# A change to a kernel

A Trainium2 kernel in raw Bass. Each change is traced through the code before it is run; then its result is given, and at the end why.

## The inputs

From the reference program:

~~~python
D_MODEL = 1024
BATCH = 1
SEQ = 256
DEPTH = 4
N_MIXERS = 3
HEAD_DIM = 64
RMS_EPS = 1e-6
NSA_HEADS = 16
NSA_GROUPS = 4
NSA_REP = NSA_HEADS // NSA_GROUPS
NSA_KV = NSA_GROUPS * HEAD_DIM
CMP_BLOCK = 32
CMP_STRIDE = 16
CMP_HIDDEN = 256
SLC_BLOCK = 64
SLC_TOPK = 16
WINDOW = 512
WIN_QBLOCK = 128
NSA_Q_CHUNK = 64
NSA_IN = NSA_HEADS * HEAD_DIM + 6 * NSA_KV + 3 * NSA_HEADS
NSA_SPLITS = [NSA_HEADS * HEAD_DIM + i * NSA_KV for i in range(7)]
MOBA_HEADS = 16
MOBA_BLOCK = 256
MOBA_TOPK = 3
MOBA_Q_CHUNK = 32
CONV_WIDTH = 3
D_FF = -(-8 * D_MODEL // (3 * 256)) * 256
DEPTH_2 = 2
MEM_LEN = 256
N_MIXERS_2 = 2
N_LAYERS_A = (DEPTH_2 + 1) // 2
N_LAYERS_B = DEPTH_2 // 2
MEM_HEADS = 4
MEM_HEAD_DIM = 128
MEM_W = MEM_HEADS * MEM_HEAD_DIM
CHUNK = 128
A_WIDTH = D_MODEL
A_GROUPS = 8
A_GROUP_DIM = A_WIDTH // A_GROUPS
MLA_HEADS = 8
Q_LORA = 512
KV_LORA = 256
NOPE_DIM = 128
ROPE_DIM = 64
V_DIM = 128
QK_DIM = NOPE_DIM + ROPE_DIM
ROPE_BASE = 10000.0
Q_BLOCK = 128
def setup_inputs(seed=0):
    out = dict(first_inputs(seed))
    for name, value in second_inputs(seed + 1).items():
        if name != "x":
            out[name + "_2"] = value
    return out
def setup_inputs(seed=0):
    import zlib
    import numpy as np
    out = dict(_drawn_inputs(seed))
    spreads = {}
    factors = {'mem_norm_g_2': 3.344,
     'mem_qn_g_2': 4.887,
     'mem_kn_g_2': 3.466,
     'a_ln_b_2': 2.711,
     'b_q_norm_g_2': 3.79,
     'b_qn_g_2': 3.256,
     'b_kn_g_2': 5.362,
     'moe_b_group_2': 3.065,
     'moe_b_expert_2': 3.12}
    for name, (base, spread) in spreads.items():
        noise = np.random.default_rng([zlib.crc32(name.encode()), seed]).standard_normal(out[name].shape)
        drawn = base * np.exp(spread * noise) if base else spread * noise
        out[name] = __import__('jax').numpy.asarray(drawn.astype(out[name].dtype))
    for name, factor in factors.items():
        out[name] = (out[name] * factor).astype(out[name].dtype)
    return out
~~~

## The kernel

This version passes the check below. Parts that the changes do not touch are left out, as marked.

~~~python
import math
from contextlib import ExitStack
import concourse.bass as bass
import numpy as np
from concourse import mybir
from concourse.alu_op_type import AluOpType as ALU
F32 = mybir.dt.float32
F32R = mybir.dt.float32r
BF16 = mybir.dt.bfloat16
I32 = mybir.dt.int32
ACT = mybir.ActivationFunctionType
AX = mybir.AxisListType.X
P = 128
T = 2
S = T * P
D = 1024
KD = D // P
PIECE = 2048
# ... lines 19 to 25 left out
HD = 64
NSA_G, NSA_R = 4, 4
NCMP = 16
MEM_H, MEM_D = 4, 128
MLA_H, NOPE, ROPE, VD = 8, 128, 64, 128
# ... lines 31 to 33 left out
WHOLE = 4
PER_TILE = (N_EXPERT - WHOLE) // 4
# ... lines 36 to 43 left out
        self.at = 0
        self.readers = [[]] * 4
# ... lines 46 to 48 left out
        self.chunk = self.act_z = self.dve_z = 0
        self.chunk_free = []
# ... lines 51 to 71 left out
def build(nc, a, out):
    ctx = ExitStack()
    with ctx:
        def sb(name, shape, dt=F32):
            return ctx.enter_context(nc.sbuf_tensor(name, shape, dt))
        def sem(name):
            return ctx.enter_context(nc.semaphore(name))
        bank = [ctx.enter_context(nc.psum_tensor(f"bank{i}", [P, 512], F32)) for i in range(8)]
# ... lines 80 to 85 left out
        side = sb("side", [P, T, 2048])
# ... lines 87 to 95 left out
        def over_tile(name, shape, at, dt=F32R):
# ... lines 97 to 121 left out
        mem = z[:, :, D:2 * D]
# ... lines 123 to 131 left out
        freq = sb("freq", [P, ROPE // 2])
        rows = z[:, 0, 2 * D:2 * D + 2 * P].rearrange("p (a b) -> p a b", a=2)
        gT = sb("gT", [P, P])
        rT = sb("rT", [P, P])
        final_gain = side[:, 0, D:2 * D]
        ln_gain = side[:, 1, 0:D]
        ln_bias = side[:, 1, D:2 * D]
# ... lines 139 to 145 stand in the diff
        wsT = kT[:, 0:4, :].rearrange("p a b -> p (a b)").rearrange("p (g s) -> p g s", g=8)
        w2k = sb("w2k", [P, 2, 2, HD])
        w2v = sb("w2v", [P, 2, HD])
# ... lines 149 to 160 left out
        blk = side[:, :, 0:D].rearrange("p i (j c) -> p i j c", c=P)
        hid = side[:, 0, 0:FF]
        hidden_x = side[:, 0, 1024:1024 + FF]
        hidden_w = side[:, 0, 1024 + FF:1024 + 2 * FF]
# ... lines 165 to 167 left out
        hk = side[:, 0, FF:FF + P].rearrange("p (k c) -> p k c", k=2)
        hv = sb("hv", [P, 2, NSA_G, NSA_R, 32])
        vbd = mqT[:, :, :].rearrange("p g (r d) -> p g r d", r=NSA_R)
        pc = side[:, 1, 0:D].rearrange("p (t g r c) -> p t g r c", t=T, g=NSA_G, r=NSA_R)
        pcT = side[:, 1, D:2 * D].rearrange("p (t g s) -> p t g s", t=T, g=NSA_G)
# ... lines 173 to 210 left out
        gN2 = sb("gN2", [P, 2, KD])
        lg = sb("lg", [P, T, 36])
# ... lines 213 to 219 stand in the diff
        piece_loaded = [sem(f"piece_loaded{i}") for i in range(RING + 1)]
        head_made = sem("head_made")
        tail_made = sem("tail_made")
        piece_used = sem("piece_used")
        act_z_read = sem("act_z_read")
        dve_z_read = sem("dve_z_read")
        fill_ready = sem("fill_ready")
        act_fill_read = sem("act_fill_read")
        dve_fill_read = sem("dve_fill_read")
        split_head = sem("split_head")
        split_tail = sem("split_tail")
# ... lines 231 to 263 left out
        gains_ready = sem("gains_ready")
        router_heads = sem("router_heads")
        router_split = sem("router_split")
# ... lines 267 to 273 stand in the diff
        blocks_head = sem("blocks_head")
        blocks_tail = sem("blocks_tail")
        hidden_copied = sem("hidden_copied")
        hidden_cubed = sem("hidden_cubed")
        hidden_exp = sem("hidden_exp")
        hidden_done = sem("hidden_done")
# ... lines 280 to 286 stand in the diff
        cmp_kv_copied = sem("cmp_kv_copied")
        cmp_shifted = sem("cmp_shifted")
# ... lines 289 to 341 left out
        def over(ap, shape, *at):
            for k in at:
                ap = ap.unsqueeze(k)
            return ap.broadcast_to(shape)
        def walk(e):
            e["setup"]()
            mem_src = lambda t, k: mem[:, t, k * P:(k + 1) * P]
            e["prep"](mem_src, KD, G_MEM, "mem")
            e["stats"](lambda t: mem[:, t, :], D)
            e["gemm_in"](a["w_mem_kv_2"], 0, KD, [(0, 512)], lambda t, c, w: z[:, t, 1536 + c:1536 + c + w])
            e["gemm_in"](a["w_mem_kv_2"], 0, KD, [(512, 512)], lambda t, c, w: mv[:, t, c - 512:c - 512 + w])
            for i in range(4):
# ... lines 354 to 356 left out
                zdst = lambda t, c, w: z[:, t, c:c + w]
                qdst = lambda t, c, w: zdst(t, c, w).rearrange("p (r g d) -> p g r d", r=NSA_R, g=2)
                e["prep"](h_src, KD, G_MIX + 8 * i, "x" if i == 0 else "h")
# ... lines 360 to 366 stand in the diff
                    if i == 0:
                        e["norm_memory_keys"]()
                    e["nsa_blocks"](j)
                    e["gemm_in"](w_in, 0, KD, [(512, 512)], qdst, between=lambda: e["nsa_split"](j))
                    if i == 0:
                        e["memory_keys"]()
                    e["nsa_compress"](j)
                    e["gemm_in"](w_in, 0, KD, [(1536, 358)], zdst, between=lambda: e["nsa_gelu"](j))
                    e["nsa_queries"](j)
                    e["gemm_in"](w_in, 0, KD, [(1894, 358)], zdst)
                    e["nsa_hidden"](j)
# ... lines 378 to 383 stand in the diff
                    e["moba_flips"](0)
                    e["gemm_in"](a["moba_w_in"][0], 0, KD, [(2048, 512)], zdst)
                    e["moba_flips"](1)
                    e["moba"](a["moba_w_in"][0], (2560, 512), zdst)
                    e["prep"](o_src, KD, None, "o")
                    e["gemm_out"](a["moba_w_out"][0], KD)
                else:
                    for cols, then, half in (((1024, 2048), "conv_product", 0), ((1536,), "conv_taps", 0),
                                             ((2560,), "conv_product", 1), ((0,), "conv_taps", 1), ((512,), None, 0)):
                        e["gemm_in"](a["conv_w_in"][0], 0, KD, [(c, 512) for c in cols], zdst)
# ... lines 394 to 396 left out
                    e["gemm_out"](a["conv_w_out"][0], KD)
                e["prep"](h_src, KD, G_FFN + 8 * i, "h")
                e["stats"](lambda t: h[:, t, :], D)
                e["glu"](11, lambda u, w, k0: a[("ffn_w_gate", "ffn_w_up")[w]][i, k0 * P:(k0 + 4) * P, bass.ds(u * FF, FF)]
# ... lines 401 to 403 left out
            e["stats"](lambda t: h[:, t, :], D)
            e["final_norm"]()
            for i in range(2):
                e["prep"](h_src, KD, G_N1 + 8 * i, "h")
                e["stats"](lambda t: h[:, t, :], D)
                if i == 0:
                    e["gemm_in"](a["a_w_in_2"][0], 0, KD, [(1024, 512), (1536, 512)], zdst, gelu=True)
# ... lines 411 to 417 left out
                else:
# ... lines 419 to 425 left out
                    w_in = a["b_w_in_2"][0]
# ... lines 427 to 504 left out
        def heads_of_64(branch):
            jobs = []
            for n in range(16):
# ... lines 508 to 511 left out
                for t in range(T):
# ... lines 513 to 520 left out
                    jobs.append(dict(scale=None, terms=[(queries[:, t * P:(t + 1) * P], keys)], nk=nk, extra=extra, diag=t, head=n,
                                     v=vals, col=HD * side_of, dv=HD, out=o[:, t, n * HD:(n + 1) * HD],
# ... lines 523 to 525 left out
        def heads_of_mla():
            return [dict(scale=(8 + 8 * (n // 4), n % 4, 5 + n // 4),
# ... lines 528 to 531 left out
                         v=[side[:, kt, D + VD * n:D + VD * (n + 1)] for kt in range(t + 1)], col=0, dv=VD, first=True,
                         out=o[:, t, n * VD:(n + 1) * VD], gate=None)
                    for n in range(MLA_H) for t in range(T)]
        def flips_of_pairs(src, col, dst, n, first=0):
            return [([src[:, t, col + k * P:col + (k + 1) * P] for k in (2 * f, 2 * f + 1) for t in range(T)],
# ... lines 537 to 541 left out
        def flips_nsa():
            keys = lambda col, dst: [([z[:, t, col + g * P:col + (g + 1) * P] for g in range(2) for t in range(T)], dst, P, 1.0)]
            return ([(s, d, m, 1.0) for s, d, m in flips_of_pairs(side, 0, kT, 8)],
                    flips_of_queries("nsa", lambda k: [z[:, t, k * P:(k + 1) * P] for t in range(T)]) + keys(1536, key_pairs[:, :, NCMP:]),
                    keys(2048, kT[:, 12:14, :]))
        def flips_moba():
            todo = (flips_of_queries("moba", lambda k: [z[:, t, k * P:(k + 1) * P] for t in range(T)])
# ... lines 549 to 554 stand in the diff
        def flips_conv():
            return ([(s, d, m, 1.0) for s, d, m in flips_of_pairs(z, 0, qT, 8)],
                    [(s, d, m, 1.0) for s, d, m in flips_of_pairs(z, D, kT, 8)])
        def flips_memq(col, gain):
            return [(s, d, m, gain) for s, d, m in flips_of_pairs(z, col, mqT, 4)]
        def flips_mla():
            q_nope = lambda n, t: z[:, t, 1344 + QK * n:1344 + QK * n + NOPE]
            k_nope = lambda n, t: side[:, t, NOPE * n:NOPE * (n + 1)]
# ... lines 563 to 569 left out
        def flips_mixing():
            return [([side[:, 0, (4 * f + g) * P:(4 * f + g + 1) * P] for g in range(4)],
# ... lines 572 to 576 left out
            raw_slot.extend(n % RING for n in range(len(raw_slot), c0 + 3))
            width_of.extend([PIECE] * (3 * N_EXPERT))
            raw_slot.extend((c0 + n % 4 - 1) % RING if n % 4 else RING for n in range(3 * N_EXPERT - 3))
# ... lines 580 to 600 stand in the diff
                         glu=lambda units, *x: width_of.extend([PIECE] * (3 * units)),
                         nsa_compress=lambda j: width_of.extend([PIECE] * 4), moe=plan_moe,
                         moba=lambda w, chunk, dst: plan_in(w, 0, KD, [chunk], dst)))
# ... lines 604 to 609 left out
        def _(sp):
# ... lines 611 to 615 left out
            def gemm_in(w, k0, K, chunks, dst, gelu=False, back=1, defer=False, between=None, pick=None):
# ... lines 617 to 628 left out
            def gemm_out(w, K):
# ... lines 630 to 635 left out
            def glu(units, up, down):
# ... lines 637 to 677 left out
            def setup():
                sp.dma_start(mem, a["mem_2"][0].rearrange("(t p) n -> p t n", p=P)).then_inc(mem_loaded, 16)
            def prep(src, K, gain, source, first=0):
# ... lines 681 to 696 left out
            def final_norm():
# ... lines 698 to 700 left out
                for dst, src in ((final_gain, a["norm_final"].rearrange("(o n) -> o n", o=1)),
                                 (ln_gain, a["a_ln_g_2"]), (ln_bias, a["a_ln_b_2"])):
                    sp.dma_start(dst, src.broadcast_to([P, D])).then_inc(wide_loaded, 16)
# ... lines 704 to 730 left out
            walk(plan | dict(setup=setup, prep=prep, gemm_in=gemm_in, gemm_out=gemm_out, glu=glu, nsa_compress=nsa_compress,
                             moba=lambda w, chunk, dst: gemm_in(w, 0, KD, [chunk], dst), final_norm=final_norm, moe=moe))
# ... lines 733 to 736 left out
        def _(pe):
            c = Tally()
            def setup():
                pe.wait_ge(consts_made, 1)
                pe.wait_ge(early_rows_loaded, 16 * 2)
                nc.tensor.transpose(bank[0][:, 0:EARLY], rows[0:EARLY, 0, :], ident[0:EARLY, 0:EARLY]).then_inc(gains_banked, 1)
            def late_setup():
# ... lines 744 to 749 stand in the diff
                for s, v in c.readers[c.at]:
                    pe.wait_ge(s, v)
# ... lines 752 to 754 left out
                c.readers[c.at] = free
                c.fill += 1
                c.at = (c.at + 1) % 4
            def prep(src, K, gain, source, first=0):
# ... lines 759 to 762 left out
                elif source == "z":
                    pe.wait_ge(act_z_read, c.act_z)
                    pe.wait_ge(dve_z_read, c.dve_z)
# ... lines 766 to 775 left out
            def stats(src, width):
# ... lines 777 to 781 left out
            def chunk_bank_free():
                if c.chunk >= 2:
                    act_n, dve_n = c.chunk_free[c.chunk - 2]
                    pe.wait_ge(act_z_read, act_n)
                    pe.wait_ge(dve_z_read, dve_n)
# ... lines 787 to 803 left out
            def gemm_in(w, k0, K, chunks, dst, gelu=False, back=1, defer=False, between=None, pick=None):
# ... lines 805 to 811 left out
            def gemm_out(w, K):
# ... lines 813 to 831 left out
            def glu(units, up, down):
# ... lines 833 to 897 left out
            def flips_copied():
                pe.wait_ge(act_fill_read, c.act_f)
                pe.wait_ge(dve_fill_read, c.dve_f)
            def attend(part, jobs, beside={}):
                flips_copied()
                units = units_of(jobs)
                for i in range(len(units) + 3):
                    if i < len(units):
# ... lines 906 to 911 left out
                        for t, (q, (lo, hi)) in enumerate(zip(unit, score_spans(unit))):
                            for m, (lhs, rhs) in enumerate(q["terms"]):
                                ins = nc.tensor.matmul(s[:, lo:hi], lhs, rhs, start=(m == 0 and not masked),
# ... lines 915 to 925 left out
                    if i >= 3:
# ... lines 927 to 929 left out
                        for t, (q, (lo, hi)) in enumerate(zip(unit, spans(unit))):
                            for at in range(lo, hi, P):
                                ins = nc.tensor.matmul(pv_spot(t), probsT_of(u)[:, at:at + P], q["v"][(at - lo) // P],
                                                       start=(at == lo), stop=(at == hi - P))
                        ins.then_inc(pv_ready, 1)
                c.job += len(units)
            def memory_keys():
# ... lines 937 to 943 stand in the diff
            def nsa_compress(j):
                y = bank[7][:, :].rearrange("p (k n) -> p k n", k=2)
                for s, v in c.readers[3]:
                    pe.wait_ge(s, v)
                pe.wait_ge(blocks_tail, j + 1)
                for kind in range(2):
                    for b in range(2):
                        pe.wait_ge(tail_made, c.piece + 1)
                        r = c.piece % RING
                        for jj in range(8):
                            q = 8 * b + jj
                            ins = three(y[:, kind, :], blocks_h[:, q * P:(q + 1) * P], blocks_l[:, b, jj * P:(jj + 1) * P],
# ... lines 956 to 958 left out
                c.readers[3] = [(hidden_copied, j + 1)]
            def nsa_gelu(j):
                pass
            def nsa_queries(j):
                act_n, dve_n = c.chunk_free[c.chunk - 2]
                pe.wait_ge(act_z_read, act_n)
                pe.wait_ge(dve_z_read, dve_n)
                flips(flips_nsa()[1][0:4])
                pe.wait_ge(act_z_read, c.act_z)
                pe.wait_ge(dve_z_read, c.dve_z)
# ... lines 969 to 989 left out
            def nsa(j):
                act_n, dve_n = c.chunk_free[c.chunk - 2]
                pe.wait_ge(act_z_read, act_n)
                pe.wait_ge(dve_z_read, dve_n)
                pe.wait_ge(cmp_kv_copied, j + 1)
                def chunks_read():
                    pe.wait_ge(act_z_read, c.act_z)
                    pe.wait_ge(dve_z_read, c.dve_z)
# ... lines 998 to 1025 left out
            def moba_flips(f):
                act_n, dve_n = c.chunk_free[c.chunk - 2]
                pe.wait_ge(act_z_read, act_n)
                pe.wait_ge(dve_z_read, dve_n)
                flips(flips_moba()[f])
            def moba(w, chunk, dst):
                pe.wait_ge(act_z_read, c.act_z)
                pe.wait_ge(dve_z_read, c.dve_z)
                def values_piece(k):
                    return lambda: chunk_piece(0, KD, k, chunk[1])
                def values_in():
                    c.chunk_read(False)
                    pe.wait_ge(act_z_read, c.act_z)
                    pe.wait_ge(dve_z_read, c.dve_z)
# ... lines 1040 to 1045 left out
            def conv():
                act_n, dve_n = c.chunk_free[c.chunk - 2]
                pe.wait_ge(act_z_read, act_n)
                pe.wait_ge(dve_z_read, dve_n)
                flips(flips_conv()[0][0:2])
                pe.wait_ge(act_z_read, c.act_z)
                pe.wait_ge(dve_z_read, c.dve_z)
# ... lines 1053 to 1060 left out
            def gmlp_queries():
                pe.wait_ge(act_z_read, c.act_z)
                pe.wait_ge(dve_z_read, c.dve_z)
# ... lines 1064 to 1073 left out
            def gmlp():
                act_n, dve_n = c.chunk_free[c.chunk - 2]
                pe.wait_ge(act_z_read, act_n)
                pe.wait_ge(dve_z_read, dve_n)
                def chunks_read():
                    pe.wait_ge(act_z_read, c.act_z)
                    pe.wait_ge(dve_z_read, c.dve_z)
# ... lines 1081 to 1087 left out
            def mla_queries(f):
                if f:
                    pe.wait_ge(keys_scaled, f)
                    if f == 2:
                        act_n, dve_n = c.chunk_free[c.chunk - 2]
                        pe.wait_ge(act_z_read, act_n)
                        pe.wait_ge(dve_z_read, dve_n)
                    flips(flips_mla()[f - 1])
            def mla_flips(f):
                if f == 0:
                    act_n, dve_n = c.chunk_free[c.chunk - 2]
                    pe.wait_ge(act_z_read, act_n)
                    pe.wait_ge(dve_z_read, dve_n)
# ... lines 1101 to 1104 left out
            def mla():
                pe.wait_ge(act_z_read, c.act_z)
                pe.wait_ge(dve_z_read, c.dve_z)
# ... lines 1108 to 1283 left out
                c.h += 4
                c.halves = True
# ... lines 1286 to 1292 stand in the diff
                      conv=conv, final_norm=final_norm,
                      gmlp=gmlp, gmlp_norms=gmlp_norms, gmlp_values=gmlp_values, gmlp_queries=gmlp_queries,
# ... lines 1295 to 1297 left out
        def _(act):
# ... lines 1299 to 1315 left out
            def setup():
# ... lines 1317 to 1323 left out
                nc.scalar.activation(gT[:, 0:EARLY], bank[0][:, 0:EARLY], ACT.Copy).then_inc(gains_ready, 1)
                act.wait_ge(gains_ready, 1)
            def late_setup():
# ... lines 1327 to 1332 stand in the diff
                nc.scalar.activation(sinb[:, :, :], ang[:, 0, :, :], ACT.Sin)
                nc.scalar.activation(cosb[:, :, :], ang[:, 0, :, :], ACT.Sin, scale=0.5).then_inc(sines_ready, 1)
            def prep(src, K, gain, source, first=0):
# ... lines 1336 to 1357 left out
            def stats(src, width):
# ... lines 1359 to 1364 left out
            def chunk_out(norm, chunk, dst, gelu):
# ... lines 1366 to 1369 left out
                for t in range(T if gelu else 1):
                    r = T * norm + t
                    y = dst(t, c0, width)
                    nc.scalar.activation(y, as_dst(bank[pair + t][:, 0:width], y), ACT.Gelu if gelu else ACT.Copy, scale=rstd[:, r:r + 1]).then_inc(act_z_read, 1)
                c.chunk_read(gelu)
            def gemm_in(w, k0, K, chunks, dst, gelu=False, back=1, defer=False, between=None, pick=None):
# ... lines 1376 to 1386 left out
            def gemm_out(w, K):
# ... lines 1388 to 1392 left out
            def glu(units, up, down):
# ... lines 1394 to 1432 left out
            def flips(todo):
                for blocks, dst, m, scale in todo:
                    who, _ = c.flip_reader(act_fill_read, dve_fill_read)
                    if who == "act":
# ... lines 1437 to 1440 left out
                        ins.then_inc(act_fill_read, 1)
                    c.fill += 1
                    c.at = (c.at + 1) % 4
            def attend(part, jobs, beside={}):
                units = units_of(jobs)
                for i in range(len(units) + 3):
                    if i < len(units):
                        unit, u = units[i], c.job + i
                        wait(act, probT_ready, u - 3)
                        for t, ((lo, hi), (at, to)) in enumerate(zip(spans(unit), key_spans(unit))):
# ... lines 1451 to 1454 left out
                            nc.scalar.activation(probs(u)[:, lo:hi], score_bank(part, u)[:, at:to], ACT.Exp,
# ... lines 1456 to 1467 left out
            def norm_memory_keys():
                pass
            def memory_keys():
                flips([(s, d, m, 1.0) for s, d, m in flips_of_pairs(z, 1536, mkT, 4)])
            def nsa_blocks(j):
# ... lines 1473 to 1479 stand in the diff
                for _ in range(4):
                    step()
                act.wait_ge(piece_used, c.piece)
                for kind in range(2):
                    b = 64 * kind
                    ins = nc.scalar.activation(hidden_x[b:b + 64, :], bank[7][b:b + 64, kind * FF:(kind + 1) * FF], ACT.Copy)
# ... lines 1486 to 1492 left out
            def nsa_hidden(j):
                act.wait_ge(hiddenT, j + 1)
                for k in range(2):
                    nc.scalar.activation(hk[:, k, :], bank[7][:, k * P:k * P + 64], ACT.Copy)
                    ins = nc.scalar.activation(hv[:, k, :, :, 0:NCMP],
                                               over(bank[7][:, k * P + 64:k * P + 128].rearrange("p (g c) -> p g c", g=4),
                                                    [P, NSA_G, NSA_R, NCMP], 2), ACT.Copy)
                ins.then_inc(hiddenT_copied, 1)
            def nsa_keys_values(j):
                act.wait_ge(cmp_kv, j + 1)
                for r in range(2):
                    b = HD * r
                    nc.scalar.activation(key_pairs[b:b + HD, :, 0:NCMP],
# ... lines 1506 to 1510 left out
            def nsa(j):
                act.wait_ge(act_z_read, c.act_z)
                act.wait_ge(dve_z_read, c.dve_z)
# ... lines 1514 to 1553 left out
            def gmlp_queries():
                act.wait_ge(act_z_read, c.act_z)
                act.wait_ge(dve_z_read, c.dve_z)
# ... lines 1557 to 1573 left out
            def mla_key_squares(f):
                act.wait_ge(act_z_read, c.act_z)
                act.wait_ge(dve_z_read, c.dve_z)
# ... lines 1577 to 1584 left out
            def mla_queries(f):
                if f:
                    flips(flips_mla()[f - 1])
                act.wait_ge(act_z_read, c.act_z)
                act.wait_ge(dve_z_read, c.dve_z)
# ... lines 1590 to 1613 left out
            def moe(i):
# ... lines 1615 to 1692 left out
                c.piece = c0 + 3 * N_EXPERT - 1
                step()
# ... lines 1695 to 1701 stand in the diff
                      conv=conv, final_norm=final_norm,
                      gmlp=gmlp, gmlp_norms=gmlp_norms, gmlp_values=gmlp_values, gmlp_queries=gmlp_queries,
# ... lines 1704 to 1706 left out
        def _(dve):
# ... lines 1708 to 1729 left out
            def setup():
                make_tail(0, width_of[0])
# ... lines 1732 to 1737 stand in the diff
                for i in range(2):
                    link(nc.vector.scalar_tensor_tensor(qkg[:, i:i + 1], gT[:, G_MQ + i:G_MQ + i + 1], float(MEM_D) ** -0.5,
# ... lines 1740 to 1742 left out
                link(nc.vector.tensor_scalar(gqr[:, :], gqr[:, :], float(QK) ** -0.5 * float(HD) ** 0.5, None, ALU.mult))
# ... lines 1744 to 1746 left out
                for t in range(T):
                    link(nc.vector.tensor_scalar(ang[:, 0, t, :], freq[:, :], r1[:, 0, t:t + 1], None, ALU.mult))
                magic = 1.5 * 2.0 ** 23
                link(nc.vector.tensor_scalar(ang[:, 1, :, :], ang[:, 0, :, :], 1.0 / (2 * math.pi), magic, ALU.mult, ALU.add))
                link(nc.vector.tensor_scalar(ang[:, 1, :, :], ang[:, 1, :, :], magic, None, ALU.subtract))
# ... lines 1752 to 1754 left out
                for part in (part1, part2, part3):
                    link(nc.vector.scalar_tensor_tensor(ang[:, 0, :, :], ang[:, 1, :, :], -part, ang[:, 0, :, :],
                                                        ALU.mult, ALU.add))
                nc.vector.tensor_scalar(ang[:, 0, :, :], ang[:, 0, :, :], 3.1415925, -3.1415925, ALU.min, ALU.max)\
# ... lines 1759 to 1761 left out
                link(nc.vector.tensor_scalar(cosb[:, :, :], cosb[:, :, :], -2.0, 1.0, ALU.mult, ALU.add))
            def prep(src, K, gain, source, first=0):
# ... lines 1764 to 1784 left out
            def stats(src, width):
# ... lines 1786 to 1790 left out
            def chunk_out(norm, chunk, dst):
# ... lines 1792 to 1796 left out
                nc.vector.tensor_scalar(y, as_dst(bank[2 * (c.chunk % 2) + 1][:, 0:width], y), rstd[:, r:r + 1], None, ALU.mult).then_inc(dve_z_read, 1)
                c.chunk_read(False)
            def gemm_in(w, k0, K, chunks, dst, gelu=False, back=1, defer=False, between=None, pick=None):
# ... lines 1800 to 1813 left out
            def add_residual():
                for hf in range(2):
                    for t in range(T):
# ... lines 1817 to 1822 left out
                        nc.vector.tensor_tensor(x, x, bank[2 * t + hf][:, :], ALU.add).then_inc(h_ready, 1)
                c.h += 4
            def gemm_out(w, K):
# ... lines 1826 to 1828 left out
            def glu(units, up, down):
# ... lines 1830 to 1869 left out
            def flips(todo):
                for blocks, dst, m, scale in todo:
                    who, _ = c.flip_reader(act_fill_read, dve_fill_read)
                    if who == "dve":
# ... lines 1874 to 1877 left out
                        ins.then_inc(dve_fill_read, 1)
                    c.fill += 1
                    c.at = (c.at + 1) % 4
            def attend(part, jobs, beside={}):
                units = units_of(jobs)
                for i in range(len(units) + 3):
# ... lines 1884 to 1911 left out
                    if i >= 3:
# ... lines 1913 to 1915 left out
                        for t, q in enumerate(unit):
# ... lines 1917 to 1920 left out
                            else:
                                ins = nc.vector.scalar_tensor_tensor(q["out"], y, inv[:, k:k + 1], q["out"], ALU.mult, ALU.add)
                        ins.then_inc(o_ready, 1)
                c.job += len(units)
            def norm_heads(x, tmp, width, n):
                view = lambda b: b[:, 0:T * n].rearrange("p (t n) -> p t n", t=T)
                link(nc.vector.tensor_tensor(tmp, x, x, ALU.mult))
                link(nc.vector.tensor_reduce(view(ssh), tmp, AX, ALU.add))
                nc.vector.tensor_scalar(varh[:, 0:T * n], ssh[:, 0:T * n], 1.0 / width, EPS, ALU.mult, ALU.add)\
# ... lines 1930 to 1935 left out
            def norm_memory_keys():
                dve.wait_ge(act_z_read, 2)
                dve.wait_ge(dve_z_read, 2)
                x = heads4(z[:, :, 1536:2048])
                r = norm_heads(x, heads4(z[:, :, 2048:2560]), MEM_D, MEM_H)
                nc.vector.tensor_tensor(x, x, over(r, [P, T, MEM_H, MEM_D], 3), ALU.mult).then_inc(keys_normed, 1)
            def memory_keys():
                flips([(s, d, m, 1.0) for s, d, m in flips_of_pairs(z, 1536, mkT, 4)])
            def nsa_blocks(j):
                flips(flips_nsa()[0])
                dve.wait_ge(act_fill_read, c.act_f)
# ... lines 1947 to 1953 stand in the diff
                                        ALU.subtract).then_inc(blocks_tail, 1)
            def nsa_compress(j):
# ... lines 1956 to 1959 left out
                link(nc.vector.tensor_scalar(hidden_w, hidden_w, 0.044715, 1.0, ALU.mult, ALU.add))
                link(nc.vector.tensor_tensor(hidden_w, hidden_w, hidden_x, ALU.mult))
                nc.vector.tensor_scalar(hidden_w, hidden_w, -50.0, None, ALU.max).then_inc(hidden_cubed, 1)
            def nsa_gelu(j):
                dve.wait_ge(hidden_exp, j + 1)
                link(nc.vector.tensor_scalar(hidden_w, hidden_w, 1.0, None, ALU.add))
# ... lines 1966 to 1973 left out
            def nsa(j):
                def gates():
                    dve.wait_ge(gate_exp, j + 1)
                    link(nc.vector.tensor_scalar(gate[:, :, :], gate[:, :, :], 1.0, None, ALU.add))
# ... lines 1978 to 2005 left out
                def output(m):
                    def run():
# ... lines 2008 to 2011 left out
                        nc.vector.tensor_tensor(x, x, bank[3][:, :], ALU.add).then_inc(cmp_out_copied, 1)
# ... lines 2013 to 2030 left out
            def conv_product(half):
                dve.wait_ge(act_z_read, c.act_z)
                dve.wait_ge(dve_z_read, c.dve_z)
                x, u = (z[:, :, at + 512 * half:at + 512 * half + 512] for at in (D, 2 * D))
                nc.vector.tensor_tensor(x, x, u, ALU.mult).then_inc(conv_in, 1)
            def conv_taps(half):
                flips(flips_conv()[1][2 * half:2 * half + 2])
                dve.wait_ge(act_fill_read, c.act_f)
                dve.wait_ge(dve_fill_read, c.dve_f)
# ... lines 2040 to 2049 left out
            def conv():
                flips(flips_conv()[0])
                dve.wait_ge(act_fill_read, c.act_f)
                dve.wait_ge(dve_fill_read, c.dve_f)
# ... lines 2054 to 2070 left out
            def gmlp_norms():
                flips(flips_mixing())
                dve.wait_ge(act_z_read, c.act_z)
# ... lines 2074 to 2078 left out
                nc.vector.tensor_scalar(lnr[:, :], mvar[:, :, 1], EPS, None, ALU.add).then_inc(ln_var, 1)
# ... lines 2080 to 2099 left out
            def gmlp_mixing():
                dve.wait_ge(act_z_read, c.act_z)
                dve.wait_ge(mixed, 1)
                mix(range(0, 4))
            def gmlp():
                def mix_rest():
                    dve.wait_ge(act_z_read, c.act_z)
# ... lines 2107 to 2135 left out
            def scale_keys(i):
# ... lines 2137 to 2141 left out
                nc.vector.tensor_tensor(kn, kn, over(rk, [P, T, 4, NOPE], 3), ALU.mult).then_inc(keys_scaled, 1)
            def turn_queries(i):
                dve.wait_ge(act_z_read, c.act_z)
                dve.wait_ge(dve_z_read, c.dve_z)
# ... lines 2146 to 2175 left out
            def moe(i):
# ... lines 2177 to 2388 left out
                for hf in range(2):
                    for t in range(T):
                        c.outputs += 1
                        dve.wait_ge(output_ready, c.outputs)
# ... lines 2393 to 2399 stand in the diff
                      conv=conv, final_norm=final_norm,
                      gmlp=gmlp, gmlp_norms=gmlp_norms, gmlp_values=gmlp_values, gmlp_queries=gmlp_queries,
# ... lines 2402 to 2404 left out
        def _(pool):
# ... lines 2406 to 2411 left out
            def setup():
# ... lines 2413 to 2416 left out
                for i in range(2):
                    pool.dma_start(wr[:, i, :, 0:N_GROUP], a["moe_w_group_2"][i].rearrange("(k p) n -> p k n", p=P))\
                        .then_inc(small_loaded, 16)
                    pool.dma_start(wr[:, i, :, N_GROUP:36], a["moe_w_expert_2"][i].rearrange("(k p) n -> p k n", p=P))\
# ... lines 2421 to 2426 left out
                pool.dma_start(gqr[:, :], a["b_qn_g_2"][0:1, NOPE:QK].broadcast_to([P, ROPE])).then_inc(small_loaded, 16)
                pool.dma_start(gkr[:, :], a["b_kn_g_2"][0:1, NOPE:QK].broadcast_to([P, ROPE])).then_inc(small_loaded, 16)
# ... lines 2429 to 2487 left out
                for s in range(4):
                    lo = WHOLE + PER_TILE * s
                    number(rank[:, lo:lo + PER_TILE], [[4, PER_TILE]], WHOLE - 1 + s)
                    g.memset(base[:, lo:lo + PER_TILE], float(P * s))
                    number(turn[:, lo:lo + PER_TILE], [[1, PER_TILE]], 0)
                    ins = g.affine_select(out=same_tile[:, lo:lo + PER_TILE], in_=same_tile[:, lo:lo + PER_TILE], compare_op=ALU.is_ge,
                                          fill=0.0, base=-lo, pattern=[[0, PER_TILE]], channel_multiplier=1)
                ins.then_inc(consts_made, 1)
            def stats(src, width):
# ... lines 2497 to 2504 left out
            def count_flips(n):
                for _ in range(n):
                    c.flip_reader(act_fill_read, dve_fill_read)
            def norm_memory_keys():
                head_rms(MEM_H)
            def memory_keys():
                count_flips(2)
            def gemm_in(w, k0, K, chunks, dst, gelu=False, back=1, defer=False, between=None, pick=None):
                if between:
# ... lines 2514 to 2536 stand in the diff
            def gmlp_norms():
                count_flips(2)
                pool.wait_ge(act_fill_read, c.act_f)
                pool.wait_ge(dve_fill_read, c.dve_f)
# ... lines 2541 to 2562 left out
            walk(plan | dict(setup=setup, stats=stats, gemm_in=gemm_in, gemm_out=residual, glu=residual, final_norm=final_norm, moe=moe,
                             norm_memory_keys=norm_memory_keys, memory_keys=memory_keys, nsa_blocks=nsa_blocks, nsa_queries=lambda j: count_flips(5),
# ... lines 2565 to 2580 left out
~~~

## The check

Each version is built for the chip and then run in the instruction-level simulator with its race detector on. The run must end, and the outputs must be finite and agree with the reference within bounds. A version can fail by a data race, a semaphore race, a deadlock, NaN or inf, wrong values, a read of memory that it has not written, or a refusal by the build. The simulator fills memory that was never written with NaN and refuses most reads of bytes that still belong to an earlier tile. The race detector takes semaphore waits and drains, with what follows from them, as order. Queue order serves between TensorE's matmuls and transposes, except in the row-tile case below; on another engine it does not order a compute instruction's write after an earlier compute instruction's read, whatever the distance. It also counts as data races, when nothing orders them, two engines on one PSUM bank and 32-partition quadrant, reads included; two matmuls from different row tiles of one tiling mode into one bank and quadrant; and two Pool instructions in which different Q7 cores both read or both write the same 16 partitions, the cores being counted from each operand's start partition. A wait on an engine's compute instruction covers its earlier compute instructions. Most reads of SBUF or PSUM bytes last written under another tensor's name are refused, padding included.

## Change 1, to the kernel above

~~~diff
--- before.py
+++ after.py
@@ -139,7 +139,7 @@
         gqr = sb("gqr", [P, ROPE])
         gkr = sb("gkr", [P, ROPE])
         mbias = sb("mbias", [P, 2, 36])
-        wr = z[:, 1, 2 * D:2 * D + 2 * KD * 36].rearrange("p (i k n) -> p i k n", i=2, k=KD)
+        wr = z[:, :, 2608:2608 + KD * 36].rearrange("p i (k n) -> p i k n", k=KD)
         wrhl = sb("wrhl", [P, 2, KD, 72], F32R)
         wrh, wrl = wrhl[:, :, :, 0:36], wrhl[:, :, :, 36:72]
         twofold = sb("twofold", [P, 36])
@@ -213,7 +213,7 @@
         rt = sb("rt", [P, 8, T, 8])
         r1 = sb("r1", [P, 8, T])
         qkg = sb("qkg", [P, 3])
-        ang = z[:, 0, 2560:2560 + 2 * T * ROPE // 2].rearrange("p (a t f) -> p a t f", a=2, t=T)
+        ang = z[:, :, 2896:2896 + T * ROPE // 2].rearrange("p a (t f) -> p a t f", t=T)
         cosb = sb("cosb", [P, T, ROPE // 2])
         sinb = sb("sinb", [P, T, ROPE // 2])
         krr = sb("krr", [P, T, ROPE])
@@ -267,7 +267,6 @@
         angles_ready = sem("angles_ready")
         sines_ready = sem("sines_ready")
         keys_normed = sem("keys_normed")
-        keys_doubled = sem("keys_doubled")
         gate_exp = sem("gate_exp")
         gates_ready = sem("gates_ready")
         blocks_ready = sem("blocks_ready")
@@ -280,7 +279,6 @@
         late_keys_turned = sem("late_keys_turned")
         late_keys_copied = sem("late_keys_copied")
         hiddenT = sem("hiddenT")
-        pool_blocks_ready = sem("pool_blocks_ready")
         probs_padded = sem("probs_padded")
         hiddenT_copied = sem("hiddenT_copied")
         cmp_kv = sem("cmp_kv")
@@ -360,7 +358,8 @@
                 e["stats"](lambda t: h[:, t, :], D)
                 if i % 3 == 0:
                     w_in = a["nsa_w_in"][j]
-                    e["gemm_in"](w_in, 0, KD, [(1024, 512)], zdst)
+                    e["gemm_in"](w_in, 0, KD, [(1024, 512)],
+                                 lambda t, c, w: side[:, t, 0:1024].rearrange("p (n r d) -> p n r d", r=2, d=HD))
                     if i == 0:
                         e["late_setup"]()
                     e["gemm_in"](w_in, 0, KD, [(0, 512)], qdst)
@@ -378,6 +377,8 @@
                     e["gemm_in"](w_in, 0, KD, [(2252, 356)], zdst, between=lambda: e["nsa_keys_values"](j))
                     e["nsa"](j)
                     e["prep"](o_src, KD, None, "o")
+                    if i == 0:
+                        e["last_setup"]()
                     e["gemm_out"](a["nsa_w_out"][j], KD)
                 elif i == 1:
                     e["gemm_in"](a["moba_w_in"][0], 0, KD, [(512 * c, 512) for c in range(4)], zdst)
@@ -549,6 +550,8 @@
                     + [(s, d, m, 1.0) for s, d, m in flips_of_pairs(z, D, kT, 8)])
             return todo[0:6], todo[6:8]
         def as_dst(x, dst):
+            if len(dst.shape) == 4 and dst.shape[1] == 8:
+                return over(x.rearrange("p (n d) -> p n d", d=HD), dst.shape, 2)
             return x if len(dst.shape) == 2 else x.rearrange("p (g r d) -> p g r d", r=NSA_R, g=2)
         def copies_of(dst, scale):
             return dst if isinstance(dst, tuple) else ((dst, scale),)
@@ -580,21 +583,18 @@
         def plan_in(w, k0, K, chunks, dst, gelu=False, back=1, defer=False, between=None, pick=None):
             kp = min(K, 4)
             width_of.extend(kp * width for _, width in chunks for _ in range(0, K, kp))
-        def add_positions(engine, kind, j, between=lambda ins: None):
+        def add_positions(engine, kind, j):
             for s in range(2):
                 lo = HD * s
                 for jh in range(2):
                     at = (R_POSK, R_POSV)[kind] + 16 * j + 8 * jh
                     x = kT[lo:lo + HD, 4 * kind:4 * kind + 4, :].rearrange("p g (c j s) -> p j g c s", j=8, s=2)
                     y = blk[lo:lo + HD, jh, :, 64 * kind:64 * kind + 64].rearrange("p j (g c) -> p j g c", g=4)
-                    for g in range(NSA_G):
-                        ins = engine.tensor_tensor(y[:, :, g, 0:15], x[:, :, g, jh:jh + 15, s],
-                                                   over(rT[lo:lo + HD, at:at + 8], [HD, 8, 15], 2), ALU.add)
-                if s == 0:
-                    between(ins)
+                    ins = engine.tensor_tensor(y[:, :, :, 0:15], x[:, :, :, jh:jh + 15, s],
+                                               over(rT[lo:lo + HD, at:at + 8], [HD, 8, 4, 15], 2, 3), ALU.add)
             return ins
         nothing = lambda *x, **y: None
-        plan = dict.fromkeys(("setup", "late_setup", "prep", "stats", "norm_memory_keys", "memory_keys", "nsa_blocks",
+        plan = dict.fromkeys(("last_setup", "setup", "late_setup", "prep", "stats", "norm_memory_keys", "memory_keys", "nsa_blocks",
                               "nsa_split", "nsa_compress", "nsa_gelu", "nsa_queries", "nsa_hidden", "nsa_keys_values", "nsa", "moba_flips", "conv_product", "conv_taps", "conv", "final_norm", "gmlp_norms", "gmlp_queries",
                               "gmlp_values", "gmlp_mixing", "gmlp", "mla_key_rope", "mla_key_squares", "mla_queries", "mla_flips", "mla"), nothing)
         walk(plan | dict(gemm_in=plan_in, gemm_out=lambda w, K: width_of.extend([PIECE] * (K // 2)),
@@ -744,6 +744,7 @@
                 pe.wait_ge(rows_loaded, 16 * 13)
                 nc.tensor.transpose(bank[7][:, 0:124], rows[0:124, 0, :], ident[0:124, 0:124])
                 nc.tensor.transpose(bank[7][:, 128:216], rows[0:88, 1, :], ident[0:88, 0:88]).then_inc(gains_banked, 1)
+                c.readers[3] = [(gains_ready, 2)]
             def norm_memory_keys():
                 pass
             def four(blocks, m, free):
@@ -937,7 +938,9 @@
                 pe.wait_ge(keys_normed, 1)
                 flips([(s, d, m, 1.0) for s, d, m in flips_of_pairs(z, 1536, mkT, 4)])
             def nsa_blocks(j):
-                pe.wait_ge(keys_doubled, j + 1)
+                act_n, dve_n = c.chunk_free[c.chunk - 2]
+                pe.wait_ge(act_z_read, act_n)
+                pe.wait_ge(dve_z_read, dve_n)
                 flips(flips_nsa()[0])
             def nsa_split(j):
                 pass
@@ -1286,7 +1289,7 @@
             def final_norm():
                 c.h += 2
                 c.halves = False
-            walk(dict(setup=setup, late_setup=late_setup, prep=prep, stats=stats, gemm_in=gemm_in, gemm_out=gemm_out, glu=glu,
+            walk(dict(setup=setup, late_setup=late_setup, last_setup=nothing, prep=prep, stats=stats, gemm_in=gemm_in, gemm_out=gemm_out, glu=glu,
                       norm_memory_keys=norm_memory_keys, memory_keys=memory_keys, nsa_blocks=nsa_blocks, nsa_split=nsa_split,
                       nsa_compress=nsa_compress, nsa_gelu=nsa_gelu, nsa_queries=nsa_queries, nsa_hidden=nsa_hidden,
                       nsa_keys_values=nsa_keys_values, nsa=nsa, moba_flips=moba_flips, moba=moba, conv_product=conv_product, conv_taps=conv_taps,
@@ -1327,6 +1330,7 @@
                 act.wait_ge(gains_banked, 2)
                 nc.scalar.activation(gT[:, EARLY:124], bank[7][:, EARLY:124], ACT.Copy)
                 nc.scalar.activation(rT[:, 0:88], bank[7][:, 128:216], ACT.Copy).then_inc(gains_ready, 1)
+            def last_setup():
                 act.wait_ge(small_loaded, 16 * 13)
                 nc.scalar.activation(wrh, wr[:, :, :, :], ACT.Copy).then_inc(router_heads, 1)
                 act.wait_ge(angles_ready, 1)
@@ -1473,7 +1477,6 @@
                 flips(flips_nsa()[0])
             def nsa_split(j):
                 act.wait_ge(blocks_ready, j + 1)
-                act.wait_ge(pool_blocks_ready, j + 1)
                 nc.scalar.activation(blocks_h[:, :].rearrange("p (i n) -> p i n", i=2), side[:, :, 0:D], ACT.Copy)\
                     .then_inc(blocks_head, 1)
             def nsa_compress(j):
@@ -1695,7 +1698,7 @@
                 y_heads(3)
                 c.unit += 18
                 c.h += 4
-            walk(dict(setup=setup, late_setup=late_setup, prep=prep, stats=stats, gemm_in=gemm_in, gemm_out=gemm_out, glu=glu,
+            walk(dict(setup=setup, late_setup=late_setup, last_setup=last_setup, prep=prep, stats=stats, gemm_in=gemm_in, gemm_out=gemm_out, glu=glu,
                       norm_memory_keys=norm_memory_keys, memory_keys=memory_keys, nsa_blocks=nsa_blocks, nsa_split=nsa_split,
                       nsa_compress=nsa_compress, nsa_gelu=nsa_gelu, nsa_queries=nsa_queries, nsa_hidden=nsa_hidden,
                       nsa_keys_values=nsa_keys_values, nsa=nsa, moba_flips=moba_flips, moba=moba, conv_product=conv_product, conv_taps=conv_taps,
@@ -1732,6 +1735,7 @@
                 dve.wait_ge(gains_ready, 1)
             def late_setup():
                 dve.wait_ge(gains_ready, 2)
+            def last_setup():
                 dve.wait_ge(router_heads, 1)
                 nc.vector.tensor_tensor(wrl, wr[:, :, :, :], wrh.bitcast(F32), ALU.subtract)\
                     .then_inc(router_split, 1)
@@ -1947,7 +1951,9 @@
                 dve.wait_ge(dve_fill_read, c.dve_f)
                 for i in range(2):
                     nc.vector.memset(blk[:, i, :, :].rearrange("p j (g c) -> p j g c", c=NCMP)[:, :, :, 15:16], 0.0)
-                add_positions(nc.vector, 0, j).then_inc(blocks_ready, 1)
+                for kind in range(2):
+                    ins = add_positions(nc.vector, kind, j)
+                ins.then_inc(blocks_ready, 1)
             def nsa_split(j):
                 dve.wait_ge(blocks_head, j + 1)
                 nc.vector.tensor_tensor(blocks_l, side[:, :, 0:D], blocks_h[:, :].rearrange("p (i n) -> p i n", i=2).bitcast(F32),
@@ -2393,7 +2399,7 @@
                         x = h[:, t, hf * 512:(hf + 1) * 512]
                         nc.vector.tensor_tensor(x, x, acc(t, hf)[:, :], ALU.add).then_inc(h_ready, 1)
                 c.h += 4
-            walk(dict(setup=setup, late_setup=late_setup, prep=prep, stats=stats, gemm_in=gemm_in, gemm_out=gemm_out, glu=glu,
+            walk(dict(setup=setup, late_setup=late_setup, last_setup=last_setup, prep=prep, stats=stats, gemm_in=gemm_in, gemm_out=gemm_out, glu=glu,
                       norm_memory_keys=norm_memory_keys, memory_keys=memory_keys, nsa_blocks=nsa_blocks, nsa_split=nsa_split,
                       nsa_compress=nsa_compress, nsa_gelu=nsa_gelu, nsa_queries=nsa_queries, nsa_hidden=nsa_hidden,
                       nsa_keys_values=nsa_keys_values, nsa=nsa, moba_flips=moba_flips, moba=moba, conv_product=conv_product, conv_taps=conv_taps,
@@ -2514,23 +2520,8 @@
                     between()
                 for _ in chunks:
                     c.chunk_read(gelu)
-            def double(j, chunk, kinds):
-                act_n, dve_n = c.chunk_free[chunk]
-                pool.wait_ge(act_z_read, act_n)
-                pool.wait_ge(dve_z_read, dve_n)
-                for kind, col in kinds:
-                    for t in range(T):
-                        ins = nc.gpsimd.tensor_copy(
-                            side[:, t, 512 * kind:512 * kind + 512].rearrange("p (g r d) -> p g r d", g=4, r=2),
-                            over(z[:, t, col:col + 256].rearrange("p (g d) -> p g d", g=4), [P, NSA_G, 2, HD], 2))
-                ins.then_inc(keys_doubled, 1)
             def nsa_blocks(j):
-                double(j, c.chunk - 2, ((0, 1024), (1, 1280)))
                 count_flips(4)
-                pool.wait_ge(act_fill_read, c.act_f)
-                pool.wait_ge(dve_fill_read, c.dve_f)
-                add_positions(nc.gpsimd, 1, j, link).then_inc(pool_blocks_ready, 1)
-                pool.wait_ge(pool_blocks_ready, j + 1)
             def nsa_hidden(j):
                 pool.wait_ge(hidden_done, j + 1)
                 nc.gpsimd.memset(side[:, 1, 0:D], 0.0).then_inc(probs_padded, 1)
~~~

### Trace

1. The diff, hunk by hunk.
 - `wr` moves to z columns 2608..2895 of both t rows.
 - `ang` moves to z columns 2896..2959 of both rows.
 - Semaphores `keys_doubled` and `pool_blocks_ready` are removed.
 - NSA chunk (1024,512) goes to `side[:, t, 0:1024]` viewed as [P,8,2,64] instead of z.
 - `last_setup` is added after `prep(o)` at i = 0.
 - `as_dst` gets a branch for 4-D destinations with `shape[1] == 8`.
 - `add_positions` loses its g loop and its `between` argument.
 - PE `late_setup` sets `c.readers[3]`; PE `nsa_blocks` waits on chunk counts.
 - ACT and DVE split `late_setup` in two; ACT `nsa_split` loses one wait; DVE adds both kinds; Pool loses `double` and its additions.

2. Sizes. KD*36 = 288, so `wr` ends at 2896. T*ROPE//2 = 64, so `ang` ends at 2960. `u` in `conv_product` reaches column 3072, so both lie inside z. The shapes stay [P,2,8,36] and [P,2,2,32], so `wr[:, i, :, 0:N_GROUP]` and `ang[:, 0, t, :]` keep their meaning.

3. Do these bytes survive until `last_setup`? Memory chunks write 1536..2047, and `norm_memory_keys` uses 1536..2559. NSA chunks start at 0, 512, 1536, 1894 and 2252, and the last ends at 2252+356 = 2608, exactly where `wr` begins. `rows` is at 2048..2303 of t = 0. No printed write before `last_setup` touches 2608..2959. The first later printed one is moba chunk (2560,512), after layer 0's output and FFN. Scratch in left-out NSA lines cannot be checked.

4. `norm_memory_keys` on DVE writes 2048..2559 as its temporary, over `rows`. Is PE's read of `rows` still ordered before it? DVE `late_setup` keeps `dve.wait_ge(gains_ready, 2)`. ACT raises that after `gains_banked` 2, raised by PE's last transpose. Closed. The old `wr` also lay under this temporary; the new one does not, so postponing its read loses nothing there.

5. `last_setup` handshakes. ACT waits for `small_loaded` 16*13, copies `wrh` and raises `router_heads`. DVE waits for that, subtracts, computes the angles and raises `angles_ready`; ACT then waits for 1 and runs Sin. Neither waits on something behind the other. PE's dictionary has `last_setup=nothing`; SP and Pool take it from `plan`. No KeyError follows. Of the printed values made there, `qkg` is used with the memory queries, while printed `memory_keys` uses gain 1.0. The angles serve MLA, and the router serves moe. The lines that fill `r1` are left out.

6. The new destination. At t, `side[:, t, 0:1024].rearrange("p (n r d) -> p n r d", r=2, d=HD)` is [128,8,2,64]. `as_dst` turns the bank's 512 columns into [128,8,64], unsqueezes at 2, and broadcasts to [128,8,2,64]. Column n*128 + r*64 + d receives bank column n*64 + d. The removed copy put kind*512 + g*128 + r*64 + d from z column 1024 + 256*kind + 64*g + d. With n = 4*kind + g these agree. `qdst` has shape [128,2,4,64], so its `shape[1]` is 2 and the old branch still serves it. The operands have three free dimensions, and the bank is read by one engine per t: ACT for t = 0, DVE for t = 1.

7. Does anything still need z columns 1024..1535 as compression inputs? The printed NSA flips read z from 0, 1536 and 2048, plus `side`; no printed read uses 1024..1535 in NSA.

8. Is writing `side` earlier safe at j = 1? The chunk copy follows its matmuls, which need `prep(h)` after layer 2's residual. Printed users of `side` lie before that residual or after this chunk. Any FFN uses of `side` are left out, though their product must feed the same residual. At j = 0 no printed earlier use exists.

9. PE `nsa_blocks`. At i = 0 the chunks are memory 0 and 1, then 2 (columns 1024) and 3 (columns 0). With `c.chunk` = 4, `c.chunk - 2` = 2 names the side chunk. At j = 1 the same two-chunk distance holds. The waits on `act_z_read` and `dve_z_read` cover the writes of both t rows, so `flips_nsa()[0]` reads complete data.

10. Bank 7. `late_setup` transposes into bank 7 and ACT copies it out after chunk 2. A wait for chunk 2's reads alone does not cover those copies. Could a flip overwrite bank 7 early? `c.readers[3] = [(gains_ready, 2)]` makes the next user wait, through `for s, v in c.readers[c.at]`. ACT raises `gains_ready` to 2 on its second bank 7 copy, which covers the first. What of the dropped old readers? They read the prep fills, whose splits chunk 2's matmuls consumed. Closed.

11. `add_positions`. x is `kT` viewed as (p, j, g, c, s) with j = 8, s = 2, c = 16. The slice gives [64,8,4,15]; for jh = 1 it takes c 1..15, inside 16. y is [64,8,4,15], with steps 128, 16, 1. `rT[lo:lo+64, at:at+8]` unsqueezed at 2 and then 3 is [64,8,1,1], broadcast to [64,8,4,15]. The values equal those of the g loop. Are three free dimensions legal? The Trainium skill, on scalar operands, calls this layout three 3-D patterns, and its SBUF page keeps partitions in a separate channel count. So j, g, c fit. Both SBUF inputs start at `lo`, 0 or 64, so their quadrants agree.

12. Order around `blk`. DVE waits for `act_fill_read` and `dve_fill_read` before its memsets, so PE's reads of `side` and both engines' `kT` writes are done. Memsets cover column 15 of each 16, additions 0..14, so they are disjoint. `blocks_ready` rises on the last addition of kind 1, s = 1, jh = 1. The check says that such a wait covers the engine's earlier instructions, so kind 0 and the memsets are covered. ACT reads after that wait. DVE `nsa_split` reads after `blocks_head`, which follows ACT's wait, so its own read-after-write is ordered too.

13. Pool. Its next printed `side` write is `memset(side[:, 1, 0:D], 0.0)` after `hidden_done`. PE flips precede the DVE additions, and the head and tail copies precede the compression that yields `hidden`. Removing Pool's fill waits leaves that chain intact. `count_flips(4)` stays, so its counters match. The waits on both removed semaphores go with their increments: PE's for `keys_doubled`, and ACT's and Pool's for `pool_blocks_ready`. No hang arises from them.

14. Weighing. No printed line fails. The riskiest new access is the `side` chunk output read by PE, closed by `pe.wait_ge(dve_z_read, dve_n)` with its ACT twin. Bank 7 is closed by `c.readers[3]`. What remains is unseen scratch in z above 2608, or in `r1`, during layer 0. The forecast is a pass.

Verdict before the run: it passes the check (chance of passing: 82 in 100).

### Result

The version passed the check. It also gave the right result on a Trainium2 chip.

## Why change 1 passed

A near version failed with a data race:

~~~text
PsumBankConflict: PSUM bank conflict (core 0): PE WRITE(bank7) and the earlier Activation READ(bank7) both use PSUM bank 7, partitions 0-31, and nothing orders them: the earlier instruction is Activation instruction #36 and engine PE is only synchronized with Activation instructions through #34.
Prior Instruction I-12439 : ACT Activation out=[dt.float32@rT_set:[[128, 128], [1, 88]]] in=[dt.float32@bank7_set+128:[[512, 128], [1, 88]], 0, 1, 0] func=ActivationFunctionType.Copy  update:S[gains_ready]++1
[cut]
~~~

From that version to this one:

~~~diff
--- before.py
+++ after.py
@@ -745,4 +745,5 @@
                 nc.tensor.transpose(bank[7][:, 0:124], rows[0:124, 0, :], ident[0:124, 0:124])
                 nc.tensor.transpose(bank[7][:, 128:216], rows[0:88, 1, :], ident[0:88, 0:88]).then_inc(gains_banked, 1)
+                c.readers[3] = [(gains_ready, 2)]
             def norm_memory_keys():
                 pass
~~~

The likeliest break is PSUM bank 7 after `late_setup`. PE transposes the late gains into it, and ACT copies them out with two `ACT.Copy` instructions, the second raising `gains_ready` to 2. PE's new wait in `nsa_blocks` uses `c.chunk_free[c.chunk - 2]`. That is chunk 2, whose ACT copy precedes those two, so it says nothing about bank 7.

The near version lacks only `c.readers[3] = [(gains_ready, 2)]`. Its message names the unordered read, ACT's copy into `rT`, #36, and says PE is synchronized only through #34, likely chunk 2's copy. PE's conflicting write is unnamed; likely a fill of `flips_nsa()[0]`. With the line, `for s, v in c.readers[c.at]` makes the next user of that bank wait for `gains_ready` 2.

Before the change, the cover was likely indirect: PE waited on `keys_doubled`, which Pool raised after its `norm_memory_keys`, and that likely follows DVE work behind `dve.wait_ge(gains_ready, 2)` (`head_rms` is left out).

The rule comes from the check and the message: two engines on one bank and quadrant need an order. The PSUM page agrees: TensorE writing against a ScalarE access raises `PSUM_COLLISION`. The near version on a chip: not run.

The trace in hindsight. Step 10 decided it: it asked whether chunk 2's wait covers the bank 7 copies, found that it does not, and closed on `c.readers[3]`. Step 3 is false where it says "No printed write before `last_setup` touches 2608..2959". Pool's `setup` DMAs into `wr` write 2608..2895. They are the intended contents, so its conclusion stands. Steps 3, 5 and 8 rested partly on left-out lines: NSA scratch in z, the fill of `r1`, and any FFN use of `side`. Step 10's remark on the dropped old readers also did. The simulator pass settles these doubts for the simulator, and the chip's right result agrees.

To carry over. When a change replaces a wait on another engine's semaphore by waits on chunk counts, list what the old wait covered indirectly, and check that each PSUM bank written outside the fill bookkeeping has its reader recorded, or covered by another wait, before the next fill.
